# A change to a kernel

A Trainium2 kernel in Tile for eight cores. Each change is traced through the code before it is run; then its result is given, and at the end why.

## The inputs

From the reference program:

~~~python
D_MODEL = 1024
BATCH = 1
SEQ = 256
DEPTH = 2
POOL_WINDOWS = (2, 4, 8, 16)
N_POOL_GROUPS = 4
POOL_GROUP_DIM = 64
POOL_WIDTH = N_POOL_GROUPS * POOL_GROUP_DIM
DIFF_HEADS = 6
DIFF_HEAD_DIM = 64
DIFF_V_DIM = 2 * DIFF_HEAD_DIM
DIFF_QK = 2 * DIFF_HEADS * DIFF_HEAD_DIM
DIFF_WIDTH = DIFF_HEADS * DIFF_V_DIM
DIFF_QBLOCK = 128
CONV_CH = 256
CONV_WIDTH = 31
MOBA_HEADS = 6
MOBA_HEAD_DIM = 128
MOBA_WIDTH = MOBA_HEADS * MOBA_HEAD_DIM
MOBA_BLOCK = 256
MOBA_TOPK = 3
MOBA_QCHUNK = 16
MIX_WIDTH = POOL_WIDTH + DIFF_WIDTH
AB_IN = POOL_WIDTH + 2 * DIFF_QK + DIFF_WIDTH
CD_IN = 2 * CONV_CH + 3 * MOBA_WIDTH
D_FF = -(-8 * D_MODEL // (3 * 256)) * 256
N_AB = (DEPTH + 1) // 2
N_CD = DEPTH // 2
EPS = 1e-6
NEG = -1e30
kernel_name = "hybrid_pool_diffattn_conformer_moba_trunk"
_drawn_inputs = setup_float32
def setup_float32(seed: int = 0) -> dict:
    key = jax.random.key(0)
    ks = jax.random.split(key, 20)
    f32 = jnp.float32
    def nrm(k, shape, s):
        return jax.random.normal(k, shape, f32) * s
    return {
        "x": nrm(ks[0], (BATCH, SEQ, D_MODEL), 1.0),
        "norm_mix_g": 1.0 + nrm(ks[1], (DEPTH, D_MODEL), 0.02),
        "norm_ffn_g": 1.0 + nrm(ks[2], (DEPTH, D_MODEL), 0.02),
        "norm_final_g": 1.0 + nrm(ks[3], (D_MODEL,), 0.02),
        "ab_w_in": nrm(ks[4], (N_AB, D_MODEL, AB_IN), D_MODEL ** -0.5),
        "ab_w_out": nrm(ks[5], (N_AB, MIX_WIDTH, D_MODEL), MIX_WIDTH ** -0.5),
        "pool_w": nrm(ks[6], (N_AB, N_POOL_GROUPS, POOL_GROUP_DIM, POOL_GROUP_DIM), POOL_GROUP_DIM ** -0.5),
        "pool_scale": 1.0 + nrm(ks[7], (N_AB, POOL_WIDTH), 0.02),
        "diff_lambda": nrm(ks[8], (N_AB, 4, DIFF_HEAD_DIM), 0.1),
        "diff_subln_g": 1.0 + nrm(ks[9], (N_AB, DIFF_V_DIM), 0.02),
        "cd_w_in": nrm(ks[10], (N_CD, D_MODEL, CD_IN), D_MODEL ** -0.5),
        "cd_w_out": nrm(ks[11], (N_CD, MIX_WIDTH, D_MODEL), MIX_WIDTH ** -0.5),
        "conv_w": nrm(ks[12], (N_CD, CONV_WIDTH, CONV_CH), CONV_WIDTH ** -0.5),
        "conv_b": nrm(ks[13], (N_CD, CONV_CH), 0.02),
        "conv_ln_g": 1.0 + nrm(ks[14], (N_CD, CONV_CH), 0.02),
        "conv_ln_b": nrm(ks[15], (N_CD, CONV_CH), 0.02),
        "ffn_w_gate": nrm(ks[16], (DEPTH, D_MODEL, D_FF), D_MODEL ** -0.5),
        "ffn_w_up": nrm(ks[17], (DEPTH, D_MODEL, D_FF), D_MODEL ** -0.5),
        "ffn_w_down": nrm(ks[18], (DEPTH, D_FF, D_MODEL), D_FF ** -0.5),
    }
def setup_float32(seed=0):
    import zlib
    import numpy as np
    out = dict(_drawn_inputs(seed))
    spreads = {}
    factors = {'norm_ffn_g': 3.253,
     'norm_final_g': 3.013,
     'pool_scale': 7.182,
     'diff_subln_g': 3.933,
     'conv_b': 5.781,
     'conv_ln_g': 8.0,
     'conv_ln_b': 8.0}
    for name, (base, spread) in spreads.items():
        noise = np.random.default_rng([zlib.crc32(name.encode()), seed]).standard_normal(out[name].shape)
        drawn = base * np.exp(spread * noise) if base else spread * noise
        out[name] = __import__('jax').numpy.asarray(drawn.astype(out[name].dtype))
    for name, factor in factors.items():
        out[name] = (out[name] * factor).astype(out[name].dtype)
    return out
def setup_inputs():
    return {k: jnp.asarray(v).astype(jnp.bfloat16) for k, v in setup_float32(0).items()}
~~~

## The kernel

This version passes the check below. Parts that the changes do not touch are left out, as marked.

~~~python
import numpy as np
import ml_dtypes
import concourse.bass as bass
from concourse import mybir
AF = mybir.ActivationFunctionType
ALU = mybir.AluOpType
AX = mybir.AxisListType
BF = mybir.dt.bfloat16
F32 = mybir.dt.float32
ALL = ("core_a", "core_b", "hbm")
EPS = 1e-6
WINDOWS = (2, 4, 8, 16)
def input_shard_spec():
    return {
        "ab_w_out": (None, None, ALL),
        "cd_w_out": (None, None, ALL),
    }
def _bf(a):
    return np.ascontiguousarray(a.astype(ml_dtypes.bfloat16))
def _consts():
    i = np.arange(128)
    ident = np.eye(128, dtype=np.float32)
    mask = np.where(i[None, :] <= i[:, None], 0.0, -1e30).astype(np.float32)
    c1 = _bf(np.concatenate([ident, mask], axis=1))
    bands = []
    s, t = i[:, None], i[None, :]
    for w in WINDOWS:
        inside = ((t - s) >= 0) & ((t - s) < w)
        first = np.where(inside, 1.0 / np.minimum(t + 1, w), 0.0) - ident
        own = np.where(inside, 1.0 / w, 0.0) - ident
        prev = np.where((t + 128 - s) < w, 1.0 / w, 0.0)
        bands += [first, own, prev]
    cband = _bf(np.concatenate(bands, axis=1))
    p, m = np.arange(128)[:, None], np.arange(64)[None, :]
    tok = (p % 16) == (m // 4)
    sel = [tok & (m % 4 == c) for c in range(4)] + [tok & (p // 16 == 2 * (m % 4) + e) for e in (0, 1)]
    j = np.arange(64)
    same = (j[:, None] // 4 == j[None, :] // 4).astype(np.float32)
    spread = (np.arange(4)[:, None] == (j[None, :] % 4)).astype(np.float32)
    return dict(c1=c1, cband=cband, sel=_bf(np.concatenate(sel, axis=1).astype(np.float32)),
                same=np.ascontiguousarray(same), spread=_bf(spread))
LAND = 1.5
START = (3.5, 4.3)
LOADED = {"win0": (6.5, 9.0), "lam_r": (8.4, 0.0), "vr2": (9.0, 9.5), "bands": (0.0, 9.3), "pw": (0.0, 9.4), "xc": (9.5, 9.8)}
YIELD, AHEAD = 1.2, 40
AT = {"y0": (16.1, 20.9), "h0": (19.0, 24.9), "h0s": (19.1, 25.2), "r0": (28.6, 37.8),
      "n0": (31.3, 40.6), "n0s": (31.4, 41.0), "y1": (42.8, 56.1), "h1": (45.3, 58.6),
      "h1s": (45.8, 59.1), "r1": (54.5, 67.8)}
def kernel(tc, ins, outs):
    nc = tc.nc
    groups = [list(range(8))]
    pid = nc.partition_id()
    cst = {k: nc.inline_tensor(v, name="cst_" + k) for k, v in _consts().items()}
    x = ins["x"][0]
    out = outs[0][0]
    from contextlib import ExitStack
    with ExitStack() as es:
        pool = es.enter_context(tc.sbuf_pool(name="sbuf", bufs=1))
        psum = es.enter_context(tc.psum_pool(name="psum", bufs=1))
        names = ["y0", "h0", "r0", "n0", "y1", "h1"]
        land = {(n, X): pool.tile([128, 8, 128], BF, name=f"l_{n}_{X}") for n in names for X in (0, 1)}
        for X in (0, 1):
            land["o", X] = pool.tile([64, 8, 256], BF, name=f"l_o_{X}")
            land["e", X] = pool.tile([128, 128], BF, name=f"l_e_{X}")
            land["r1", X] = pool.tile([128, 1024], BF, name=f"l_r1_{X}")
            for n in ("h0", "n0", "h1"):
                land[n + "s", X] = pool.tile([128, 8, 1], F32, name=f"l_{n}s_{X}")
        land["first", 0] = pool.tile([128, 8, 1], F32, name="l_first")
        xt = [pool.tile([128, 1024], BF, name=f"x{X}") for X in (0, 1)]
        c1 = pool.tile([128, 256], BF, name="c1")
        vr = pool.tile([8, 128], BF, name="vr")
        nc.sync.dma_start(out=xt[0][:], in_=x[0:128, :])
        nc.scalar.dma_start(out=vr[:], in_=ins["norm_mix_g"][0].rearrange("(k p) -> k p", p=128))
        nc.scalar.dma_start(out=c1[:], in_=cst["c1"][:, :])
        nc.sync.dma_start(out=xt[1][:], in_=x[128:256, :])
        keys = list(land)
        with tc.collective(replica_groups=groups, shared_outs=[land[k][:] for k in keys], sems=len(keys)) as cc:
            sem = dict(zip(keys, cc.sems))
            order = {mybir.EngineType.PE, mybir.EngineType.Activation, mybir.EngineType.DVE, mybir.EngineType.Pool,
                     mybir.EngineType.SP}
            def prog(role):
                with tc.manual_schedule(engines=order):
                    _role(nc, cc, sem, land, pool, psum, ins, cst, xt, c1, vr, x, out, pid, role)
            with tc.If(pid >= 2) as a0:
                prog(2)
            with a0.Else():
                with tc.If(pid == 0) as a1:
                    prog(0)
                with a1.Else():
                    prog(1)
class _A:
    def __init__(self, ap, key):
        self.ap, self.key = ap, key
        self.dtype = ap.dtype
    @property
    def shape(self):
        return self.ap.shape
    def __getitem__(self, i):
        return _A(self.ap[i], self.key)
    def __getattr__(self, name):
        call = getattr(self.ap, name)
        return lambda *args, **kw: _A(call(*args, **kw), self.key)
def _raw(v):
    return v.ap if isinstance(v, _A) else v
class _Op:
    __slots__ = ("id", "eng", "dur", "reads", "writes", "emit", "est", "land", "mark")
class _Stream:
    def __init__(self, gen):
        self.gen, self.pend = gen, []
class _Sched:
    def __init__(self):
        self.free, self.wrote, self.read, self.sent = {}, {}, {}, {}
        self.cur, self.n = None, 0
        self.hop, self.again = {}, {}
        self.marks, self.recent, self.gates = [], [], 0
        self.touch = {}
        self.pe = self.fill = None
        self.share = 0.0
    def add(self, eng, dur, writes, reads, emit, land=None, mark=None):
        op = _Op()
        op.id, op.eng, op.dur, op.emit, op.land = self.n, eng, dur, emit, land
        self.n += 1
        op.mark = mark
        op.writes, op.reads = set(writes), set(reads) - set(writes)
        if self.cur is None:
            self.place(op)
        else:
            self.cur.pend.append(op)
            for k in op.writes | op.reads:
                self.touch.setdefault(k, []).append(op)
    def lag(self, a, b):
        if b == "send":
            return 0.0
        return self.again.get(a, 0.0) if a == b else self.hop.get(a, 0.0)
    def ready(self, op, wrote, read):
        t = 0.0
        for k in op.reads | op.writes:
            w = wrote.get(k)
            if w is not None and (w[1] != op.eng or k in op.reads):
                t = max(t, w[0] + self.lag(w[1], op.eng))
        for k in op.writes:
            for e, r in read.get(k, {}).items():
                if e != op.eng:
                    t = max(t, r + self.lag(e, op.eng))
        return t
    def note(self, op, end, wrote, read):
        for k in op.writes:
            wrote[k] = (end, op.eng)
            read[k] = {}
        for k in op.reads:
            read[k] = dict(read.get(k, {}))
            read[k][op.eng] = max(read[k].get(op.eng, 0.0), end)
    def landing(self, op, end):
        if op.land is None:
            return end
        return max(end + LAND, AT.get(op.land[0], (0, 0))[op.land[1]])
# ... lines 157 to 175 left out
    def blocked(self, op):
        for k in op.reads | op.writes:
            for o in self.touch[k]:
                if o.id >= op.id:
                    break
                if k in o.writes or k in op.writes:
                    return True
        return False
    @staticmethod
    def burst(ops, gap):
        end = ops[0].est
        for op in ops:
            if op.est > end + gap:
                break
            end = op.est + op.dur
        return end
    def fits(self, t, mine, first):
        end = self.burst(mine, 0.02)
        late = end - first[0].est
        return late <= YIELD * max(self.burst(first, end - t) - t, 0.0)
    def due(self, op, t, heads):
        if any(o.eng != "dma" for k in op.writes for o in self.touch[k]):
            return True
        return not any(t - 0.2 < o.est < t + op.dur for h in heads for o in h.get("send", ()))
    def run(self, gens, loader):
        streams = [_Stream(g) for g in gens] + [_Stream(None)]
        self.cur = streams[-1]
        for _ in loader:
            pass
        while True:
            for st in streams:
                while st.gen is not None and len(st.pend) < AHEAD:
                    self.cur, n = st, len(st.pend)
                    if next(st.gen, self) is self:
                        st.gen = None
                    if len(st.pend) == n:
                        break
                self.cur = None
            if not any(st.pend for st in streams):
                if all(st.gen is None for st in streams):
                    return
                continue
            wrote, read = dict(self.wrote), dict(self.read)
            heads, cands = [None] * len(streams), []
            for i, st in sorted(enumerate(streams), key=lambda s: s[1].gen is not None or s[0] < len(gens)):
                free, head = {}, {}
                for op in st.pend:
                    t = max(self.ready(op, wrote, read), free.get(op.eng, self.free.get(op.eng, 0.0)))
                    if op.eng == "send":
                        t = self.ready(op, wrote, read)
                    op.est = t
                    free[op.eng] = t + op.dur
                    self.note(op, t + op.dur + 1.5 if op.eng == "dma" else self.landing(op, t + op.dur), wrote, read)
                    if op.eng not in head:
                        head[op.eng] = []
                        if not self.blocked(op):
                            cands.append((t, i, op))
                    head[op.eng].append(op)
                heads[i] = head
            now = min((t for t, _, op in cands if op.eng != "dma"), default=0.0)
            for i, (t, j, op) in enumerate(cands):
                if op.eng == "dma":
                    op.est = max(t, now)
                    cands[i] = (op.est, j, op)
            cands.sort(key=lambda c: (c[0], c[2].eng != "dma", c[1]))
            pick = None
            for t, i, op in cands:
                if op.eng == "send" or (self.due(op, t, heads) if op.eng == "dma" else all(self.fits(t, heads[i][op.eng], h[op.eng]) for h in heads[:i] if op.eng in h)):
                    pick = (i, op)
                    break
            i, op = pick or cands[0][1:]
            streams[i].pend.remove(op)
            for k in op.reads | op.writes:
                self.touch[k].remove(op)
            self.place(op)
def _size(v):
    n = 1
    for d in v.shape[1:]:
        n *= d
    return n
class _Timed:
    def __init__(self, sched, eng, kind):
        self.sched, self.eng, self.kind = sched, eng, kind
    def cost(self, name, out, args, kw):
# ... lines 260 to 262 left out
        ins = [v for k, v in (*enumerate(args), *kw.items()) if isinstance(v, _A) and k != "accum_out"]
        big = [v for v in ins if _size(v) > 1]
        if self.kind == "ACT":
            return 0.052 + 0.00083 * n + 0.093 * (len(ins) - 1 + ("accum_out" in kw))
        if self.kind == "Pool":
            return 0.505 if kw.get("op") == ALU.pow else 0.05 + 0.002 * n
        if not ins:
            return 0.01 + 0.00104 * n
        if not big:
            return 0.07 + 0.06 * (len(ins) - (1 if name in ("tensor_scalar", "tensor_copy", "reciprocal") else 2) > 0)
        narrow = all(v.dtype == BF for v in ins[:1] + [out])
        psum = [v for v in big if str(v.key).startswith("bank")]
        per = 0.00104
        if name == "tensor_reduce":
            n = max(_size(v) for v in big)
        elif name in ("tensor_copy", "tensor_scalar"):
            if not any(v.dtype == F32 for v in psum):
                per = 0.00026 if narrow and not psum and name == "tensor_scalar" else 0.00052
        elif name == "tensor_tensor" and narrow and not psum and len(out.shape) == 2:
            per = 0.00052
        return 0.066 + per * n + 0.06 * (len(ins) - len(big))
    def __getattr__(self, name):
        call = getattr(self.eng, name)
        def timed(out, *args, **kw):
            dur = self.cost(name, out, args, kw)
            vals = [*args, *kw.values()]
            writes = [v.key for v in (out, kw.get("accum_out")) if v is not None]
            reads = [v.key for v in vals if isinstance(v, _A)]
            mark = None
            if not str(out.key).startswith("bank") and len(out.shape) == 2 and out.shape[1] >= 8:
                mark = out[0:1, 0:8]
            self.sched.add(self.eng, dur, writes, reads,
                           lambda: call(_raw(out), *map(_raw, args), **{k: _raw(v) for k, v in kw.items()}), mark=mark)
        return timed
def _role(nc, cc, sem, land, pool, psum, ins, cst, xt, c1, vr, x, out, pid, role):
    attn = role == 2
    ck = _Sched()
    PE = _Timed(ck, nc.tensor, "PE")
    ck.hop = {nc.tensor: 0.197, nc.vector: 0.16, nc.scalar: 0.16, nc.gpsimd: 0.07}
    ck.again = {nc.vector: 0.06}
    mm, T = PE.matmul, PE.transpose
    ck.pe = nc.tensor
    ck.free[nc.tensor] = 1.6 if attn else 8.7
    ck.free["dma"] = 13.0 if attn else 10.0
    act = _Timed(ck, nc.scalar, "ACT").activation
    V = _Timed(ck, nc.vector, "DVE")
    G = _Timed(ck, nc.gpsimd, "Pool")
    nc.scalar.preload_act_table_set("exp_and_others")
    def sb(shape, dtype, name):
        if name in LOADED:
            ck.wrote[name] = (LOADED[name][0 if attn else 1], None)
        return _A(pool.tile(shape, dtype, name=name), name)
    banks = [[_A(psum.tile([128, 512], F32, name=f"bank{X}{i}"), f"bank{X}{i}") for i in range((4, 3)[X])] for X in (0, 1)]
    turn = [0, 0]
    def acc(X):
        turn[X] = (turn[X] + 1) % (len(banks[X]) - 1)
        return banks[X][turn[X] + 1]
    def tr(X):
        return acc(X)[:].bitcast(BF)
    def st(X):
        return banks[X][0]
    xt = [_A(t, f"x{X}") for X, t in enumerate(xt)]
    for X in (0, 1):
        ck.wrote[f"x{X}"] = (START[X], None)
    c1, vr = _A(c1, "c1"), _A(vr, "vr")
    land = {k: _A(t, k) for k, t in land.items()}
    idle = psum.tile([128, 512], F32, name="idle")
    ident, mask = c1[:, 0:128], c1[:, 128:256]
    def own(src):
        return src[:, bass.ds(pid * 128, 128)] if attn else src[:, role * 128:(role + 1) * 128]
    def ld(dst, src):
        if isinstance(dst, _A) and ck.cur is None:
            nc.sync.dma_start(out=dst.ap, in_=src)
            return
        load = isinstance(dst, _A)
        def emit():
            if load and ck.marks:
                m = ck.marks[-1]
                ck.marks.clear()
                ck.gates += 1
                nc.sync.dma_start(out=pool.tile([1, 8], m.dtype, name=f"gate{ck.gates}")[:], in_=m.ap)
            nc.sync.dma_start(out=_raw(dst), in_=_raw(src))
        ck.add("dma", _size(dst) * 256 / 2e5 + 0.1 if load else 0.2, [dst.key] if load else [], [] if load else [src.key], emit)
    def rows(src, k0, k1):
        return src[k0 * 128:k1 * 128, :].rearrange("(k p) f -> p k f", p=128)
    w0, w1 = ins["ab_w_in"][0], ins["cd_w_in"][0]
    NW0 = 384 if attn else 128
    NW1 = 384 if attn else 512
    win = [sb([128, 8, NW0], BF, "win0"), sb([128, 8, NW1], BF, "win1")]
    def load_win(l, k0, k1, js=(0, 1, 2)):
        w = (w0, w1)[l]
        if not attn:
            ld(win[l][:, k0:k1, :], rows(w[:, role * 128:(role + 1) * 128] if l == 0 else w[:, 0:512], k0, k1))
            return
        base = (256, 512)[l]
        for j in js:
            ld(win[l][:, k0:k1, j * 128:(j + 1) * 128], rows(w[:, bass.ds(pid * 128 + (base + j * 768 - 256), 128)], k0, k1))
    wo = [sb([128, 8, 128], BF, f"wo{l}") for l in (0, 1)]
    NF = 384 if attn else 256
    if attn:
        first_unit = nc.s_assert_within(pid * 384 - 256, 512, 2432, skip_runtime_bounds_check_because="on cores 2 to 7 only")
    def hidden(j, n):
        return bass.ds(first_unit + j, n) if attn else slice(role * 256 + j, role * 256 + j + n)
    wg = [sb([128, 8, NF], BF, f"wg{l}") for l in (0, 1)]
    wu = [sb([128, 8, NF], BF, f"wu{l}") for l in (0, 1)]
    wd = [sb([128, NF // 128, 1024], BF, f"wd{l}") for l in (0, 1)]
    def load_wo(l):
        for k in (0, 4):
            ld(wo[l][:, k:k + 4, :], rows(ins[("ab_w_out", "cd_w_out")[l]][0], k, k + 4))
    def load_gu(t, name, l, k, n):
        ld(t[l][:, k:k + n, :], rows(ins[name][l][:, hidden(0, NF)], k, k + n))
    NV = 4 if attn else 74
    if attn:
        load_win(0, 0, 4, (0, 1))
        load_win(0, 4, 8, (0, 1))
        load_win(0, 0, 8, (2,))
    else:
        load_win(0, 0, 4)
        load_win(0, 4, 8)
    vr2 = sb([NV, 128], BF, "vr2")
    if attn:
        lam_r = sb([128, 256], BF, "lam_r")
        ld(lam_r[:], ins["diff_lambda"][0].flatten().partition_broadcast(128))
    else:
        bands = sb([128, 2, 3, 128], BF, "bands")
        ld(bands[:], cst["cband"][:, role * 768:(role + 1) * 768].rearrange("p (g k t) -> p g k t", g=2, k=3))
        pw = sb([128, 128], BF, "pw")
        G.memset(pw[:], 0.0)
        for g in (0, 1):
            ld(pw[g * 64:(g + 1) * 64, g * 64:(g + 1) * 64], ins["pool_w"][0, 2 * role + g])
        for r0, n in ((4, "pool_scale"), (6, "conv_b"), (8, "conv_ln_g"), (10, "conv_ln_b")):
            ld(vr2[r0:r0 + 2, :], ins[n][:, :].rearrange("a (k p) -> (a k) p", p=128))
        ld(vr2[12:74, :], ins["conv_w"][0].rearrange("a (k p) -> (a k) p", p=128))
    ld(vr2[0:1, :], own(ins["norm_ffn_g"][0:1, :]))
    ld(vr2[1:2, :], own(ins["norm_mix_g"][1:2, :]))
    ld(vr2[2:3, :], own(ins["norm_ffn_g"][1:2, :]))
    ld(vr2[3:4, :], ins["diff_subln_g"][:, :])
    xc = sb([128, 2, 128], BF, "xc")
    ld(xc[:], (x[:, bass.ds(pid * 128, 128)] if attn else x[:, role * 128:(role + 1) * 128]).rearrange("(k p) f -> p k f", p=128))
    load_wo(0)
    for k in (0, 4):
        load_gu(wg, "ffn_w_gate", 0, k, 4)
    sel = sb([128, 6, 64], BF, "sel")
    same = sb([64, 64], F32, "same")
    spread = sb([4, 64], BF, "spread")
    g4 = sb([4, 256], BF, "g4")
    ld(spread[:], cst["spread"][:, :])
    ld(g4[:], ins["norm_final_g"][:].rearrange("(c f) -> c f", f=256))
    def loader():
        for l in (0, 1):
            if l == 1:
                for k in range(0, 8, 4):
                    for j in range(3) if attn else (0,):
                        load_win(1, k, k + 4, (j,))
                        yield
                load_wo(1)
                yield
                for k in range(0, 8, 2):
                    load_gu(wg, "ffn_w_gate", 1, k, 2)
                    yield
            for k in range(0, 8, 2):
                load_gu(wu, "ffn_w_up", l, k, 2)
                yield
            for j in range(NF // 128):
                ld(wd[l][:, j, :], ins["ffn_w_down"][l][hidden(j * 128, 128), :])
                yield
        ld(same[:], cst["same"][:, :])
        ld(sel[:], cst["sel"][:, :].rearrange("p (c m) -> p c m", c=6))
        yield
    ones = sb([128, 128], BF, "ones")
# ... lines 433 to 438 left out
    vec = sb([128, 8], F32, "vec")
    vec2 = sb([128, NV], F32, "vec2")
    gf = sb([64, 256], F32, "gf")
    h = [sb([128, 128], F32, f"h{X}") for X in (0, 1)]
    if attn:
        qz = [sb([128, 2, 128], BF, f"qz{X}") for X in (0, 1)]
        for X in (0, 1):
            V.memset(qz[X][:], 0.0)
        gsub = sb([128, 1], F32, "gsub")
        nlam = sb([128, 1], F32, "nlam")
    else:
        diag = [sb([128, 36, 128], BF, "diag0"), sb([128, 26, 128], BF, "diag1")]
        wh = sb([128, 62], BF, "wh")
        centre = sb([128, 3, 128], BF, "centre")
        lnh = sb([128, 4], F32, "lnh")
        V.memset(centre[:], -1.0 / 256)
    def send(key, src, **pat):
        dst = land[key][:].ap
        def emit():
            inc = cc.remote_dma_broadcast_einops(dst, src.ap, remote_sem=sem[key], **pat)
            cc.wait_inc(sem[key], inc, acquire=[dst])
        ck.add("send", 0.0, [land[key].key], [src.key], emit, land=key)
    def gather(n, X, src):
        send((n, X), src, repeat="R p f -> S p R f")
    ck.fill = lambda: nc.tensor.matmul(idle[:], ones.ap[:], frow.ap[:], start=True, stop=True)
    def fill():
        ck.add(nc.tensor, 0.25, [], ["ones", "frow"], ck.fill)
    gather("first", 0, mhalf[:, 0:1])
    def powh(m, tag):
        yield
        r = sb([128, 1], F32, tag)
        G.tensor_tensor(r[:], m, mhalf[:], op=ALU.pow)
        yield
        return r
    def setup():
        if attn:
            for _ in range(5):
                fill()
        vp = tr(0)
        T(vp[:, 0:8], vr[:], ident[0:8, 0:8])
        V.tensor_copy(vec[:], vp[:, 0:8])
        V.tensor_copy(identf[:], ident)
        yield
        if attn:
            lp = sb([128, 2, 64], F32, "lp")
            lr = lam_r[:].rearrange("p (a b c) -> p a b c", a=2, b=2)
            V.tensor_tensor(lp[:], lr[:, :, 0, :], lr[:, :, 1, :], op=ALU.mult)
            ls = sb([128, 2], F32, "ls")
            V.tensor_reduce(ls[:], lp[:], axis=AX.X, op=ALU.add)
            le = sb([128, 2], F32, "le")
            act(le[:], ls[:], AF.Exp)
            V.scalar_tensor_tensor(nlam[:], le[:, 1:2], -0.2, le[:, 0:1], op0=ALU.add, op1=ALU.subtract)
    def setup2(X):
        vp = tr(X)
        T(vp[:, 0:NV], vr2[:], ident[0:NV, 0:NV])
        V.tensor_copy(vec2[:], vp[:, 0:NV])
        yield
        for i in (0, 1):
            xcp = tr(X)
            T(xcp[:, 0:128], xc[:, i, :], ident)
            act(h[i][:], xcp[:, 0:128], AF.Copy)
        if attn:
            V.tensor_scalar(gsub[:], vec2[:, 3:4], 0.8, None, op0=ALU.mult)
            return
        V.tensor_scalar(wh[:], vec2[:, 12:74], 0.5, None, op0=ALU.mult)
        V.tensor_scalar(centre[:, 1, :], ident, -1.0 / 256, None, op0=ALU.add)
        V.tensor_scalar(lnh[:], vec2[:, 8:12], 0.5, None, op0=ALU.mult)
    ready = []
    def diags():
        while not ready:
            yield
        def some(eng, j, n):
            d, o = (diag[0], 0) if j < 36 else (diag[1], 36)
            eng.tensor_tensor(d[:, j - o:j - o + n, :], ident.unsqueeze(1).to_broadcast([128, n, 128]),
                              wh[:, j:j + n].unsqueeze(2).to_broadcast([128, n, 128]), op=ALU.mult)
        for i in range(13):
            some(G, 36 + 2 * i, 2)
            if i < 12:
                some(V, 3 * i, 3)
            yield
    def gains():
        gp = acc(1)
        mm(gp[0:64, 0:256], spread[:], g4[:], start=True, stop=True)
        act(gf[:], gp[0:64, 0:256], AF.Copy)
        yield
    kT, vS, qTs = {}, {}, [None, None]
    xT, uS = [None, None], [None, None]
    first = ((64, 0), (0, 64))
    def publish(n, X, p, col, last=False):
        hg = sb([128, 128], BF, f"hg_{n}{X}")
        V.tensor_scalar(hg[:], p, vec2[:, col:col + 1], None, op0=ALU.mult)
        gather(n, X, hg[:])
        yield
        sq = sb([128, 128], BF, f"sq_{n}{X}")
        act(sq[:], p, AF.Square)
        yield
        ss = acc(X)
        mm(ss[:, 0:1], sq[:], ones[:, 0:1], start=True, stop=True)
        yield
        s1 = sb([128, 1], F32, f"ss_{n}{X}")
        V.tensor_copy(s1[:], ss[:, 0:1])
        gather(n + "s", X, s1[:])
        yield
        if last:
            hb = sb([128, 128], BF, f"hb{X}")
            act(hb[:], p, AF.Copy)
            yield
            t = tr(X)
            T(t[:, 0:128], hb[:], ident)
            yield
            hT = h[X] = sb([128, 128], BF, f"hT{X}")
            act(hT[:], t[:, 0:128], AF.Copy)
            send(("e", X), hT[:], rearrange="R (S t) f -> S (R t) f")
        else:
            V.tensor_copy(h[X][:], p)
    def half_rstd(n, X):
        j = sb([128, 8], F32, f"rj_{n}{X}")
        m = sb([128, 1], F32, f"rm_{n}{X}")
        V.tensor_scalar(j[:], land[n + "s", X][:].rearrange("p r b -> p (r b)"), 4.0 / 1024, 4.0 * EPS,
                        op0=ALU.mult, op1=ALU.add, accum_out=m[:])
        return (yield from powh(m[:], f"rr_{n}{X}"))
    def l0_pre(X):
# ... lines 561 to 577 left out
        return (yield from powh(m[:], f"xr{X}"))
    def qkv(X, src, l, rstd, qscale, kscale):
        w = win[l]
        p, pv = acc(X), acc(X)
# ... lines 582 to 614 left out
    def probs(X, subs, res):
# ... lines 616 to 630 left out
        for u in reversed(range(subs)):
            P = sb([128, nk], BF, f"P{subs}{u}{X}")
# ... lines 633 to 636 left out
    def transposed(a, X, tag):
        n = X + 1
        t = tr(X)
        for j in range(n):
            T(t[:, j * 128:(j + 1) * 128], a[:, j * 128:(j + 1) * 128], ident)
        yield
        o = sb([128, n, 128], BF, tag)
        V.tensor_copy(o[:].rearrange("p a b -> p (a b)"), t[:, 0:n * 128])
        yield
        return o
    def l0_attn(X):
# ... lines 648 to 687 left out
        yT = sb([128, 128], BF, f"yT0{X}")
        V.tensor_scalar(yT[:], t[:, 0:128], gsub[:], None, op0=ALU.mult)
        gather("y0", X, yT[:])
    def l0_pool(X):
        r = yield from l0_pre(X)
        if X == 0:
            yield from setup2(X)
            ready.append(True)
        p = acc(X)
        for k in range(8):
            mm(p[:, 0:128], xT[X][:, k, :], win[0][:, k, :], start=(k == 0), stop=(k == 7))
        yield
        u = uS[X] = sb([128, 128], BF, f"u{X}")
        V.tensor_scalar(u[:], p[:, 0:128], r[:], None, op0=ALU.mult)
        yield
        while uS[0] is None:
            yield
        dT = st(X)
        for g in (0, 1):
            cols = slice(g * 64, (g + 1) * 64)
            if X == 0:
                mm(dT[cols, 0:128], uS[0][:, cols], bands[:, g, 0, :], start=True, stop=True)
            else:
                mm(dT[cols, 0:128], uS[0][:, cols], bands[:, g, 2, :], start=True, stop=False)
                mm(dT[cols, 0:128], uS[1][:, cols], bands[:, g, 1, :], start=False, stop=True)
        yield
        d = sb([128, 128], BF, f"dT{X}")
        V.tensor_copy(d[:], dT[:, 0:128])
        yield
        yp = acc(X)
        mm(yp[:, 0:128], pw[:], d[:], start=True, stop=True)
        yield
        yT = sb([128, 128], BF, f"yT0{X}")
        V.tensor_scalar(yT[:], yp[:, 0:128], vec2[:, 4 + role:5 + role], None, op0=ALU.mult)
        gather("y0", X, yT[:])
        ck.share = 0.6
    def out_proj(X, l):
        p = st(X)
        mm(p[:, 0:128], identf[:], h[X][:], start=True, stop=False)
        Y = land[f"y{l}", X]
        for k in range(8):
            if l == 1 and X == 0 and k < 2:
                for i in (0, 1):
                    o = first[i][0]
                    mm(p[:, o:o + 64], wo[l][:, k, :], Y[:, i, k * 64:(k + 1) * 64], start=False, stop=False)
                continue
            if l == 1 and k < 2:
                rhs = Y[:, 0:2, k * 64:(k + 1) * 64]
                o = p[:, 0:128].rearrange("p (a b) -> p a b", a=2)
            else:
                rhs, o = Y[:, k, :], p[:, 0:128]
            mm(o, wo[l][:, k, :], rhs, start=False, stop=(k == 7))
        yield
        yield from publish(f"h{l}", X, p[:, 0:128], 0 if l == 0 else 2, last=(l == 1))
    def ffn(X, l):
        n = f"h{l}"
        H = land[n, X]
        g, u = acc(X), acc(X)
        for k in range(8):
            mm(g[:, 0:NF], H[:, k, :], wg[l][:, k, :], start=(k == 0), stop=(k == 7))
            if k % 4 == 3:
                yield
# ... lines 750 to 752 left out
        for k in range(8):
            mm(u[:, 0:NF], H[:, k, :], wu[l][:, k, :], start=(k == 0), stop=(k == 7))
            if k % 4 == 3:
                yield
        yield
        th = sb([128, NF], BF, f"th{l}{X}")
        act(th[:], g[:, 0:NF], AF.Tanh, scale=rh[:])
        yield
        us = sb([128, NF], BF, f"us{l}{X}")
        act(us[:], u[:, 0:NF], AF.Copy, scale=r2[:])
        yield
        w = sb([128, NF], BF, f"fw{l}{X}")
# ... lines 765 to 784 left out
        for half in (0, 1):
# ... lines 786 to 797 left out
            if half == 0:
                act(pf[:, 0:512], ps[0][:], AF.Copy)
                yield
        act(pf[:, 512:1024], ps[1][:], AF.Copy)
        if l == 0:
            send(("r0", X), part[:], rearrange="R p S f -> S p R f")
        else:
            send(("r1", X), pf, rearrange="R (S t) f -> S (R t) f")
    def reduce0(X):
        p = st(X)
        mm(p[:, 0:128], identf[:], h[X][:], start=True, stop=False)
        R = land["r0", X]
        for k in range(8):
            mm(p[:, 0:128], ident, R[:, k, :], start=False, stop=(k == 7))
        yield
        yield from publish("n0", X, p[:, 0:128], 1)
    def l1_attn(X):
        yield from qkv(X, land["n0", X], 1, half_rstd("n0", X), 128 ** -0.5, 2.0)
        res = []
        yield from probs(X, 1, res)
        ((P, sm),) = res
        ri = sb([128, 1], F32, f"ri1{X}")
        V.reciprocal(ri[:], sm[:])
        a = sb([128, 128 * (X + 1)], BF, f"a1{X}")
        V.tensor_scalar(a[:], P[:], ri[:], None, op0=ALU.mult)
        yield
        aT = yield from transposed(a, X, f"aT1{X}")
        o = st(X)
        for kt in range(X + 1):
            mm(o[:, 0:128], vS[1, kt][:], aT[:, kt, :], start=(kt == 0), stop=(kt == X))
        yield
        yT = sb([128, 128], BF, f"yT1{X}")
        V.tensor_copy(yT[:], o[:, 0:128])
        gather("y1", X, yT[:])
    cv = []
    def l1_conv(X):
        t0 = X * 128 + first[role][X]
        lo = t0 if (role, X) == (0, 1) else max(t0 - 30, 0)
        n = t0 + 64 - lo
        H = land["n0", X]
        ls = slice(lo - X * 128, lo - X * 128 + n)
        w = win[1]
        m = 64 if n == 64 else 128
        bp, up = acc(X), acc(X)
        for p, c in ((bp, 256), (up, 0)):
            for k in range(8):
                mm(p[0:m, 0:256], H[:, k, 0:m], w[:, k, c:c + 256], start=(k == 0), stop=(k == 7))
            yield
        r = yield from half_rstd("n0", X)
        th = sb([128, 256], BF, f"cth{X}")
        act(th[0:m, :], bp[0:m, 0:256], AF.Tanh, scale=r[0:m, :])
        yield
        ur = sb([128, 256], F32, f"cur{X}")
        V.tensor_scalar(ur[0:m, :], up[0:m, 0:256], r[0:m, :], 2.0, op0=ALU.mult, op1=ALU.mult)
        yield
        gl = sb([128, 256], BF, f"cgl{X}")
        V.scalar_tensor_tensor(gl[0:m, :], th[0:m, :], 1.0, ur[0:m, :], op0=ALU.add, op1=ALU.mult)
        yield
        gt = tr(X)
        for c in (0, 1):
            T(gt[:, c * m:(c + 1) * m], gl[0:m, c * 128:(c + 1) * 128], ident[0:m, 0:m])
        yield
        if role == 0:
            while X == 1 and not cv:
                yield
            if X == 0:
                cv.append(sb([128, 2, 158], BF, "chg"))
            hg, at, base = cv[0], lo - 34, t0 - 30 - 34
        else:
            hg, at, base = sb([128, 2, 94], BF, f"chg{X}"), 94 - n, 0
            if X == 0:
                V.memset(hg[:, :, 0:30], 0.0)
        V.tensor_copy(hg[:, :, at:at + n], gt[:, 0:2 * m].rearrange("p (c t) -> p c t", c=2)[:, :, m - n:m])
        yield
        cp = [acc(X), acc(X)]
        for c in (0, 1):
            for j in range(31):
                i = 2 * j + c
                mm(cp[c][:, 0:64], diag[i >= 36][:, i - 36 * (i >= 36), :], hg[:, c, base + j:base + j + 64], start=(j == 0), stop=(j == 30))
        yield
        cb = sb([128, 2, 64], BF, f"cb{X}")
        act(cb[:, 0, :], cp[0][:, 0:64], AF.Identity, bias=vec2[:, 6:7])
        yield
        V.tensor_scalar(cb[:, 1, :], cp[1][:, 0:64], vec2[:, 7:8], None, op0=ALU.add)
        yield
        dp = acc(X)
        for c in (0, 1):
            mm(dp[0:64, 0:256], cb[:, c, :], centre[:, 1 - c:3 - c, :].rearrange("p a b -> p (a b)"), start=(c == 0), stop=(c == 1))
        yield
        dq = sb([64, 256], BF, f"cdq{X}")
        va = sb([64, 1], F32, f"cva{X}")
        act(dq[:], dp[0:64, 0:256], AF.Square, accum_out=va[:])
        dS = sb([64, 256], F32, f"cdS{X}")
        act(dS[:], dp[0:64, 0:256], AF.Copy)
        yield
        vm = sb([64, 1], F32, f"cvm{X}")
        V.tensor_scalar(vm[:], va[:], 1.0 / 256, EPS, op0=ALU.mult, op1=ALU.add)
        yield
        rs = sb([64, 1], F32, f"crs{X}")
        G.tensor_tensor(rs[:], vm[:], mhalf[0:64, :], op=ALU.pow)
        yield
        ds = sb([64, 64], F32, f"cds{X}")
        V.tensor_scalar(ds[:], identf[0:64, 0:64], rs[:], None, op0=ALU.mult)
        yield
        zp = [st(X), acc(X)]
        for c in (0, 1):
            mm(zp[c][:, 0:64], dS[:, c * 128:(c + 1) * 128], ds[:], start=True, stop=True)
        yield
        tz = sb([128, 2, 64], F32, f"ctz{X}")
# ... lines 907 to 909 left out
        for c in (1, 0):
            V.tensor_scalar(zh[:, c, :], zp[c][:, 0:64], lnh[:, c:c + 1], lnh[:, 2 + c:3 + c], op0=ALU.mult, op1=ALU.add)
        yield
        yT = sb([128, 128], BF, f"yT1{X}")
        fl = lambda t: t[:].rearrange("p a b -> p (a b)")
        V.scalar_tensor_tensor(yT[:], fl(tz), 1.0, fl(zh), op0=ALU.add, op1=ALU.mult)
        gather("y1", X, yT[:])
    def final(X):
        R = land["r1", X]
        p = st(X)
        for c in range(4):
            mm(p[0:64, 0:256], sel[:, c, :], R[:, c * 256:(c + 1) * 256], start=(c == 0), stop=False)
        for e in (0, 1):
            mm(p[0:64, e * 128:(e + 1) * 128], sel[:, 4 + e, :], land["e", X][:], start=False, stop=(e == 1))
        yield
        sq = sb([64, 256], F32, f"zsq{X}")
        ss = sb([64, 1], F32, f"zss{X}")
        act(sq[:], p[0:64, 0:256], AF.Square, accum_out=ss[:])
        yield
        tot = acc(X)
        mm(tot[0:64, 0:1], same[:], ss[:], start=True, stop=True)
        yield
        m = sb([64, 1], F32, f"zm{X}")
        V.tensor_scalar(m[:], tot[0:64, 0:1], 1.0 / 1024, EPS, op0=ALU.mult, op1=ALU.add)
        yield
        r = sb([64, 1], F32, f"zr{X}")
        G.tensor_tensor(r[:], m[:], mhalf[0:64, :], op=ALU.pow)
        yield
        o = sb([64, 256], BF, f"o{X}")
        V.scalar_tensor_tensor(o[:], p[0:64, 0:256], r[:], gf[:], op0=ALU.mult, op1=ALU.mult)
        gather("o", X, o[:])
        if role == 0:
            ld(out[X * 128:(X + 1) * 128, :].flatten().rearrange("(R p f) -> p R f", R=8, p=64), land["o", X][:])
    def stream(X):
        yield from (l0_attn if attn else l0_pool)(X)
        yield from out_proj(X, 0)
        if X == 1:
            yield from gains()
        yield from ffn(X, 0)
        yield from reduce0(X)
        yield from (l1_attn if attn else l1_conv)(X)
        yield from out_proj(X, 1)
        yield from ffn(X, 1)
        yield from final(X)
    ck.run([setup(), stream(0), stream(1)] + ([] if attn else [diags()]), loader())
    import sys as _s; print("SENT", role, {f"{a}{b}": round(t+9,1) for (a,b),t in ck.sent.items()}, file=_s.stderr, flush=True)
~~~

## The check

Each version is built for the chip and then run in the instruction-level simulator with its race detector on. The run must end, and the outputs must be finite and agree with the reference within bounds. A version can fail by a data race, a semaphore race, a deadlock, NaN or inf, wrong values, a read of memory that it has not written, or a refusal by the build. The simulator fills memory that was never written with NaN and refuses most reads of bytes that still belong to an earlier tile. Tile gives a tile its slot at its first write; tiles of one tag take their slots in the order in which the code first writes them, while other ready work may be reordered; a deadlock over slots is found when the kernel is built.

## Change 1, to the kernel above

~~~diff
--- before.py
+++ after.py
@@ -34,18 +34,23 @@
     p, m = np.arange(128)[:, None], np.arange(64)[None, :]
     tok = (p % 16) == (m // 4)
     sel = [tok & (m % 4 == c) for c in range(4)] + [tok & (p // 16 == 2 * (m % 4) + e) for e in (0, 1)]
+    pick = np.zeros((2, 2, 128, 94), np.float32)
+    for j in range(94):
+        for r in (0, 1):
+            t = r * 64 + j - 30
+            pick[r, int(t < 0), t % 128, j] = 1.0
     j = np.arange(64)
     same = (j[:, None] // 4 == j[None, :] // 4).astype(np.float32)
     spread = (np.arange(4)[:, None] == (j[None, :] % 4)).astype(np.float32)
     return dict(c1=c1, cband=cband, sel=_bf(np.concatenate(sel, axis=1).astype(np.float32)),
-                same=np.ascontiguousarray(same), spread=_bf(spread))
+                pick=_bf(pick.transpose(2, 0, 1, 3).reshape(128, 376)), same=np.ascontiguousarray(same), spread=_bf(spread))
 LAND = 1.5
 START = (3.5, 4.3)
 LOADED = {"win0": (6.5, 9.0), "lam_r": (8.4, 0.0), "vr2": (9.0, 9.5), "bands": (0.0, 9.3), "pw": (0.0, 9.4), "xc": (9.5, 9.8)}
 YIELD, AHEAD = 1.2, 40
 AT = {"y0": (16.1, 20.9), "h0": (19.0, 24.9), "h0s": (19.1, 25.2), "r0": (28.6, 37.8),
-      "n0": (31.3, 40.6), "n0s": (31.4, 41.0), "y1": (42.8, 56.1), "h1": (45.3, 58.6),
-      "h1s": (45.8, 59.1), "r1": (54.5, 67.8)}
+      "n0": (31.3, 40.7), "n0s": (31.4, 41.0), "y1": (42.8, 56.2), "h1": (45.4, 58.7),
+      "h1s": (45.9, 59.1), "r1": (54.6, 67.9)}
 def kernel(tc, ins, outs):
     nc = tc.nc
     groups = [list(range(8))]
@@ -78,16 +83,13 @@
             sem = dict(zip(keys, cc.sems))
             order = {mybir.EngineType.PE, mybir.EngineType.Activation, mybir.EngineType.DVE, mybir.EngineType.Pool,
                      mybir.EngineType.SP}
-            def prog(role):
+            def prog(attn):
                 with tc.manual_schedule(engines=order):
-                    _role(nc, cc, sem, land, pool, psum, ins, cst, xt, c1, vr, x, out, pid, role)
-            with tc.If(pid >= 2) as a0:
-                prog(2)
-            with a0.Else():
-                with tc.If(pid == 0) as a1:
-                    prog(0)
-                with a1.Else():
-                    prog(1)
+                    _role(nc, cc, sem, land, pool, psum, ins, cst, xt, c1, vr, x, out, pid, attn)
+            with tc.If(pid >= 2) as arm:
+                prog(True)
+            with arm.Else():
+                prog(False)
 class _A:
     def __init__(self, ap, key):
         self.ap, self.key = ap, key
@@ -294,8 +296,9 @@
             self.sched.add(self.eng, dur, writes, reads,
                            lambda: call(_raw(out), *map(_raw, args), **{k: _raw(v) for k, v in kw.items()}), mark=mark)
         return timed
-def _role(nc, cc, sem, land, pool, psum, ins, cst, xt, c1, vr, x, out, pid, role):
-    attn = role == 2
+def _role(nc, cc, sem, land, pool, psum, ins, cst, xt, c1, vr, x, out, pid, attn):
+    if not attn:
+        pid = nc.s_assert_within(pid, 0, 1, skip_runtime_bounds_check_because="on cores 0 and 1 only")
     ck = _Sched()
     PE = _Timed(ck, nc.tensor, "PE")
     ck.hop = {nc.tensor: 0.197, nc.vector: 0.16, nc.scalar: 0.16, nc.gpsimd: 0.07}
@@ -329,7 +332,7 @@
     idle = psum.tile([128, 512], F32, name="idle")
     ident, mask = c1[:, 0:128], c1[:, 128:256]
     def own(src):
-        return src[:, bass.ds(pid * 128, 128)] if attn else src[:, role * 128:(role + 1) * 128]
+        return src[:, bass.ds(pid * 128, 128)]
     def ld(dst, src):
         if isinstance(dst, _A) and ck.cur is None:
             nc.sync.dma_start(out=dst.ap, in_=src)
@@ -352,7 +355,7 @@
     def load_win(l, k0, k1, js=(0, 1, 2)):
         w = (w0, w1)[l]
         if not attn:
-            ld(win[l][:, k0:k1, :], rows(w[:, role * 128:(role + 1) * 128] if l == 0 else w[:, 0:512], k0, k1))
+            ld(win[l][:, k0:k1, :], rows(own(w) if l == 0 else w[:, 0:512], k0, k1))
             return
         base = (256, 512)[l]
         for j in js:
@@ -361,8 +364,10 @@
     NF = 384 if attn else 256
     if attn:
         first_unit = nc.s_assert_within(pid * 384 - 256, 512, 2432, skip_runtime_bounds_check_because="on cores 2 to 7 only")
+    else:
+        first_unit = pid * 256
     def hidden(j, n):
-        return bass.ds(first_unit + j, n) if attn else slice(role * 256 + j, role * 256 + j + n)
+        return bass.ds(first_unit + j, n)
     wg = [sb([128, 8, NF], BF, f"wg{l}") for l in (0, 1)]
     wu = [sb([128, 8, NF], BF, f"wu{l}") for l in (0, 1)]
     wd = [sb([128, NF // 128, 1024], BF, f"wd{l}") for l in (0, 1)]
@@ -385,20 +390,22 @@
         ld(lam_r[:], ins["diff_lambda"][0].flatten().partition_broadcast(128))
     else:
         bands = sb([128, 2, 3, 128], BF, "bands")
-        ld(bands[:], cst["cband"][:, role * 768:(role + 1) * 768].rearrange("p (g k t) -> p g k t", g=2, k=3))
+        ld(bands[:], cst["cband"][:, bass.ds(pid * 768, 768)].rearrange("p (g k t) -> p g k t", g=2, k=3))
         pw = sb([128, 128], BF, "pw")
         G.memset(pw[:], 0.0)
         for g in (0, 1):
-            ld(pw[g * 64:(g + 1) * 64, g * 64:(g + 1) * 64], ins["pool_w"][0, 2 * role + g])
-        for r0, n in ((4, "pool_scale"), (6, "conv_b"), (8, "conv_ln_g"), (10, "conv_ln_b")):
+            ld(pw[g * 64:(g + 1) * 64, g * 64:(g + 1) * 64], ins["pool_w"][0][bass.ds(pid * 2 + g, 1)].rearrange("a b c -> (a b) c"))
+        for r0, n in ((6, "conv_b"), (8, "conv_ln_g"), (10, "conv_ln_b")):
             ld(vr2[r0:r0 + 2, :], ins[n][:, :].rearrange("a (k p) -> (a k) p", p=128))
+        for r0 in (4, 5):
+            ld(vr2[r0:r0 + 1, :], own(ins["pool_scale"]))
         ld(vr2[12:74, :], ins["conv_w"][0].rearrange("a (k p) -> (a k) p", p=128))
     ld(vr2[0:1, :], own(ins["norm_ffn_g"][0:1, :]))
     ld(vr2[1:2, :], own(ins["norm_mix_g"][1:2, :]))
     ld(vr2[2:3, :], own(ins["norm_ffn_g"][1:2, :]))
     ld(vr2[3:4, :], ins["diff_subln_g"][:, :])
     xc = sb([128, 2, 128], BF, "xc")
-    ld(xc[:], (x[:, bass.ds(pid * 128, 128)] if attn else x[:, role * 128:(role + 1) * 128]).rearrange("(k p) f -> p k f", p=128))
+    ld(xc[:], own(x).rearrange("(k p) f -> p k f", p=128))
     load_wo(0)
     for k in (0, 4):
         load_gu(wg, "ffn_w_gate", 0, k, 4)
@@ -447,6 +454,8 @@
         gsub = sb([128, 1], F32, "gsub")
         nlam = sb([128, 1], F32, "nlam")
     else:
+        pick = sb([128, 2, 94], BF, "pick")
+        ld(pick[:], cst["pick"][:, bass.ds(pid * 188, 188)].rearrange("p (a b) -> p a b", a=2))
         diag = [sb([128, 36, 128], BF, "diag0"), sb([128, 26, 128], BF, "diag1")]
         wh = sb([128, 62], BF, "wh")
         centre = sb([128, 3, 128], BF, "centre")
@@ -523,7 +532,6 @@
         yield
     kT, vS, qTs = {}, {}, [None, None]
     xT, uS = [None, None], [None, None]
-    first = ((64, 0), (0, 64))
     def publish(n, X, p, col, last=False):
         hg = sb([128, 128], BF, f"hg_{n}{X}")
         V.tensor_scalar(hg[:], p, vec2[:, col:col + 1], None, op0=ALU.mult)
@@ -718,7 +726,7 @@
         mm(yp[:, 0:128], pw[:], d[:], start=True, stop=True)
         yield
         yT = sb([128, 128], BF, f"yT0{X}")
-        V.tensor_scalar(yT[:], yp[:, 0:128], vec2[:, 4 + role:5 + role], None, op0=ALU.mult)
+        V.tensor_scalar(yT[:], yp[:, 0:128], vec2[:, 4:5], None, op0=ALU.mult)
         gather("y0", X, yT[:])
         ck.share = 0.6
     def out_proj(X, l):
@@ -726,11 +734,6 @@
         mm(p[:, 0:128], identf[:], h[X][:], start=True, stop=False)
         Y = land[f"y{l}", X]
         for k in range(8):
-            if l == 1 and X == 0 and k < 2:
-                for i in (0, 1):
-                    o = first[i][0]
-                    mm(p[:, o:o + 64], wo[l][:, k, :], Y[:, i, k * 64:(k + 1) * 64], start=False, stop=False)
-                continue
             if l == 1 and k < 2:
                 rhs = Y[:, 0:2, k * 64:(k + 1) * 64]
                 o = p[:, 0:128].rearrange("p (a b) -> p a b", a=2)
@@ -829,51 +832,41 @@
         yT = sb([128, 128], BF, f"yT1{X}")
         V.tensor_copy(yT[:], o[:, 0:128])
         gather("y1", X, yT[:])
-    cv = []
+    glu = []
     def l1_conv(X):
-        t0 = X * 128 + first[role][X]
-        lo = t0 if (role, X) == (0, 1) else max(t0 - 30, 0)
-        n = t0 + 64 - lo
         H = land["n0", X]
-        ls = slice(lo - X * 128, lo - X * 128 + n)
         w = win[1]
-        m = 64 if n == 64 else 128
         bp, up = acc(X), acc(X)
         for p, c in ((bp, 256), (up, 0)):
             for k in range(8):
-                mm(p[0:m, 0:256], H[:, k, 0:m], w[:, k, c:c + 256], start=(k == 0), stop=(k == 7))
+                mm(p[:, 0:256], H[:, k, :], w[:, k, c:c + 256], start=(k == 0), stop=(k == 7))
             yield
         r = yield from half_rstd("n0", X)
         th = sb([128, 256], BF, f"cth{X}")
-        act(th[0:m, :], bp[0:m, 0:256], AF.Tanh, scale=r[0:m, :])
+        act(th[:], bp[:, 0:256], AF.Tanh, scale=r[:])
         yield
         ur = sb([128, 256], F32, f"cur{X}")
-        V.tensor_scalar(ur[0:m, :], up[0:m, 0:256], r[0:m, :], 2.0, op0=ALU.mult, op1=ALU.mult)
+        V.tensor_scalar(ur[:], up[:, 0:256], r[:], 2.0, op0=ALU.mult, op1=ALU.mult)
         yield
         gl = sb([128, 256], BF, f"cgl{X}")
-        V.scalar_tensor_tensor(gl[0:m, :], th[0:m, :], 1.0, ur[0:m, :], op0=ALU.add, op1=ALU.mult)
-        yield
-        gt = tr(X)
+        V.scalar_tensor_tensor(gl[:], th[:], 1.0, ur[:], op0=ALU.add, op1=ALU.mult)
+        yield
+        while len(glu) < X:
+            yield
+        glu.append(gl)
+        gt = acc(X)
         for c in (0, 1):
-            T(gt[:, c * m:(c + 1) * m], gl[0:m, c * 128:(c + 1) * 128], ident[0:m, 0:m])
-        yield
-        if role == 0:
-            while X == 1 and not cv:
-                yield
-            if X == 0:
-                cv.append(sb([128, 2, 158], BF, "chg"))
-            hg, at, base = cv[0], lo - 34, t0 - 30 - 34
-        else:
-            hg, at, base = sb([128, 2, 94], BF, f"chg{X}"), 94 - n, 0
-            if X == 0:
-                V.memset(hg[:, :, 0:30], 0.0)
-        V.tensor_copy(hg[:, :, at:at + n], gt[:, 0:2 * m].rearrange("p (c t) -> p c t", c=2)[:, :, m - n:m])
+            for i in range(X, -1, -1):
+                mm(gt[:, c * 94:(c + 1) * 94], glu[i][:, c * 128:(c + 1) * 128], pick[:, X - i, :], start=(i == X), stop=(i == 0))
+        yield
+        hg = sb([128, 2, 94], BF, f"chg{X}")
+        V.tensor_copy(hg[:].rearrange("p a b -> p (a b)"), gt[:, 0:188])
         yield
         cp = [acc(X), acc(X)]
         for c in (0, 1):
             for j in range(31):
                 i = 2 * j + c
-                mm(cp[c][:, 0:64], diag[i >= 36][:, i - 36 * (i >= 36), :], hg[:, c, base + j:base + j + 64], start=(j == 0), stop=(j == 30))
+                mm(cp[c][:, 0:64], diag[i >= 36][:, i - 36 * (i >= 36), :], hg[:, c, j:j + 64], start=(j == 0), stop=(j == 30))
         yield
         cb = sb([128, 2, 64], BF, f"cb{X}")
         act(cb[:, 0, :], cp[0][:, 0:64], AF.Identity, bias=vec2[:, 6:7])
@@ -938,7 +931,7 @@
         o = sb([64, 256], BF, f"o{X}")
         V.scalar_tensor_tensor(o[:], p[0:64, 0:256], r[:], gf[:], op0=ALU.mult, op1=ALU.mult)
         gather("o", X, o[:])
-        if role == 0:
+        if not attn:
             ld(out[X * 128:(X + 1) * 128, :].flatten().rearrange("(R p f) -> p R f", R=8, p=64), land["o", X][:])
     def stream(X):
         yield from (l0_attn if attn else l0_pool)(X)
@@ -952,4 +945,4 @@
         yield from ffn(X, 1)
         yield from final(X)
     ck.run([setup(), stream(0), stream(1)] + ([] if attn else [diags()]), loader())
-    import sys as _s; print("SENT", role, {f"{a}{b}": round(t+9,1) for (a,b),t in ck.sent.items()}, file=_s.stderr, flush=True)
+    import sys as _s; print("SENT", 2 if attn else 0, {f"{a}{b}": round(t+9,1) for (a,b),t in ck.sent.items()}, file=_s.stderr, flush=True)
~~~

### Trace

1. The hunks, in order:
   - `_consts`: new constant `pick`, [128, 376] bf16.
   - `AT`: four rows of arrival estimates change by 0.1.
   - `kernel`: three arms become two, `prog(True)` for pid >= 2 and `prog(False)` for the rest.
   - `_role`: takes `attn`; the other arm narrows `pid` to 0..1.
   - `own`, `load_win`, `hidden`, `bands`, `pw`, `xc`: static `role` slices become `bass.ds` slices on `pid`.
   - `vr2`: rows 4 and 5 both come from `own(ins["pool_scale"])`; `l0_pool` reads `vec2[:, 4:5]`.
   - New SBUF tile `pick`, [128, 2, 94].
   - `out_proj`: the special case for l == 1, X == 0 is removed, and `first` with it.
   - `l1_conv`: full 128-token tiles; the transposes become selecting matmuls into `gt = acc(X)`; list `glu`; one `chg{X}` per tile; the memset goes.
   - `final`: the output DMA is issued on cores 0 and 1.
   - The print line.

2. Does `pick` select the right tokens? `t = r * 64 + j - 30`, and `pick[r, int(t < 0), t % 128, j] = 1.0`.
   - r=0: j=0 gives t=-30, plane 1, row 98; j=29 gives t=-1, plane 1, row 127; j=30 gives plane 0, row 0; j=93 gives row 63.
   - r=1: j=0 gives t=34, plane 0; j=93 gives t=127. Plane 1 is all zero.
   - The transpose (2, 0, 1, 3) yields [128, r, plane, 94], so a core's part is 2*94 = 188 columns at pid*188. The load takes `bass.ds(pid * 188, 188)`, at most 188+188 = 376, which is in bounds.

3. The selecting matmuls: `mm(gt[:, c * 94:(c + 1) * 94], glu[i][:, c * 128:(c + 1) * 128], pick[:, X - i, :], start=(i == X), stop=(i == 0))`.
   - Contraction runs over 128 tokens, with 128 channels out and 94 columns. Both operands are bf16 in SBUF and the output is fp32 PSUM.
   - X=0: i=0 only, plane 0, start and stop both true. For r=0 the columns 0..29 are exact zeros, which replaces the removed memset.
   - X=1: i=1 with plane 0 starts; i=0 with plane 1 adds the 30 tokens before the tile. For r=1 it adds zeros.
   - Could NaN enter through 0 * garbage? `gl` is written over all 128 rows from `th[:]` and `ur[:]`, which come from `bp[:, 0:256]` and `up[:, 0:256]`, whose matmuls use all of `H[:, k, :]`. `half_rstd` returns a [128, 1] tile. Every row has been written.

4. Do the two c groups in one bank spoil each other? The Trainium skill's PSUM page says a starting matmul clears the bits of the whole bank, not the data. Group c=0 has issued its stop before c=1 starts: all these operations write the same bank key, and `blocked` holds any later toucher behind an earlier writer. The c=0 sums stay as data, and nothing accumulates onto them afterwards. The size is 188*4 = 752 bytes, under 2 KiB.

5. Bank turns: `tr(X)` also called `acc(X)`, so the number of turns is unchanged. With X=1 there are two rotating banks: say bp=1, up=2, gt=1, cp=(2, 1).
   - gt overwrites bp after the Tanh has read it, because `gl` needs `th`.
   - cp[1] shares gt's bank, and the copy into `hg` precedes it with that bank as a read key. The write is therefore held behind the read, and Tile's own tracking orders the engines.

6. Can `while len(glu) < X: yield` hang the build, or let a read pass its write?
   - X=0 never waits. X=1 waits for length 1, and stream 0 appends `cgl0` without needing anything from stream 1's convolution. A yield that adds no operation leaves the inner loop by `if len(st.pend) == n: break`, while pending operations of other streams are still picked.
   - The order of appends is forced, so glu[0] is tile 0. The write of `cgl0` was added before the append, so its id is smaller than that of stream 1's reader. `blocked` then keeps the reader from placement before the writer. The engine queues get an order consistent with the data.

7. The convolution itself: `hg[:, c, j:j + 64]`, j from 0 to 30, ends at 94, the tile's width. Column j+q holds token t0-30+j+q with t0 = X*128 + r*64. The removed code used the same alignment, with `at = 94 - n`. The copy fills all 188 elements of `chg{X}`; PSUM to SBUF on VectorE is legal. Its output is now two-dimensional and so may become a gate source: `out[0:1, 0:8]` lies inside the written tile.

8. Does the receiver agree with the new token split? `gather("y1", X, yT[:])` places core r's (c, 64) block in slot r. `rhs = Y[:, 0:2, k * 64:(k + 1) * 64]` goes to `o` viewed as (a=2, b=64), so core 0 fills tokens 0..63 and core 1 fills 64..127, for both X. Formerly `first[0][0] = 64` swapped them for X=0; writer and reader are changed together, and both arms run the same `out_proj`. Agreed.

9. The `pid` slices on cores 0 and 1.
   - `first_unit = pid * 256`: with NF=256 the hidden units are 0..511, and the other cores start at 2*384-256 = 512.
   - `cband`: 12 blocks of 128 make 1536 columns, and pid*768 + 768 <= 1536.
   - `pool_w`: pid*2+g is at most 3 of 4; `"a b c -> (a b) c"` gives [64, 64], matching the `pw` quarter.
   - `pool_scale`: [1, 128] at pid*128. Column 4 of `vec2` is that core's own scale, which replaces `4 + role`.
   - `vr2` rows 0..3, 4, 5, 6..11 and 12..73 are all written, so the 74-row transpose reads nothing unwritten.

10. The load of `pick` runs while `ck.cur is None`, so `ld` issues it at once on the sync queue; Tile orders the later matmuls behind it. Space: `pick` adds 376 bytes, while the 632-byte `chg` disappears. No growth.

11. Names: printed uses of `role` and `first` are all replaced; `ls`, `lo`, `m`, `base` and `cv` go together with their readers. In `_consts`, `t` and `j` are rebound only after their earlier use, and `j = np.arange(64)` follows the loop. The omitted lines of `l1_conv`, `ffn`, `l0_pre` and others cannot be examined for a leftover name.

12. Both cores now execute `ld(out[...], land["o", X][:])`. Core 1's `land["o", X]` is filled by the same broadcast, and its `send` already carried `cc.wait_inc(..., acquire=[dst])`, so the read is covered there. If `out` were one memory shared by the cores, two equal unordered writes would meet. The printed code takes `outs[0][0]` per program and previously left it unwritten on seven cores, which fits one output per core, but no line states it.

13. Semaphores: every core still makes one `send` per key, with the same keys and patterns. Merging two arms changes neither counts nor waits. The `AT` edits feed estimates only; `landing` affects placement, and dependencies come from keys.

14. Weighing: selection, token layout, accumulation and bounds all close by number. The riskiest new access is stream 1's read of `cgl0`, closed by `while len(glu) < X` together with the id test in `blocked`. What remains is the second writer of `out` and the builder's acceptance of the narrowed `pid` slices, neither shown to fail. The version is expected to pass.

Verdict before the run: it passes the check (chance of passing: 86 in 100).

### Result

The version passed the check.

## Why change 1 passed

A near version produced NaN or inf:

~~~text
concourse.bass_interp.WorkerFailure: Worker process crashed during simulation: 1 (exit code 1), 2 (exit code 1)
Worker 1 raised bass_rust.NonfiniteError: bank02_1030 has 128 nan elements, 1.3513513513513513%
(The other workers' errors are in this exception's `raised`, and on stderr.)
~~~

From that version to this one:

~~~diff
--- before.py
+++ after.py
@@ -398,5 +398,6 @@
         for r0, n in ((6, "conv_b"), (8, "conv_ln_g"), (10, "conv_ln_b")):
             ld(vr2[r0:r0 + 2, :], ins[n][:, :].rearrange("a (k p) -> (a k) p", p=128))
-        ld(vr2[4:5, :], own(ins["pool_scale"]))
+        for r0 in (4, 5):
+            ld(vr2[r0:r0 + 1, :], own(ins["pool_scale"]))
         ld(vr2[12:74, :], ins["conv_w"][0].rearrange("a (k p) -> (a k) p", p=128))
     ld(vr2[0:1, :], own(ins["norm_ffn_g"][0:1, :]))
~~~

The place that broke in the near version was row 5 of `vr2`. The old load filled rows 4 and 5 from the 256-wide `pool_scale`. Now each core needs only its own 128 values, and `l0_pool` reads `vec2[:, 4:5]`. No printed line uses column 5 of `vec2` any more, so row 5 looks dispensable.

It is not: `T(vp[:, 0:NV], vr2[:], ident[0:NV, 0:NV])` reads all 74 rows, and `V.tensor_copy(vec2[:], vp[:, 0:NV])` reads all 74 columns. The loop `for r0 in (4, 5)` writes `own(ins["pool_scale"])` into both rows, so every byte read is finite.

The near version loaded row 4 only and stopped with `bank02_1030 has 128 nan elements, 1.3513513513513513%`. That share makes the total 9472 = 128 x 74, which is the shape of `vp[:, 0:NV]`; 128 NaN elements are one column, the transposed row 5. The two added lines, in place of the one removed, are the only difference between the versions. The message names the bank and not the row; the row follows from the count and the differing lines.

The deciding rule is the check's: memory never written holds NaN, and a version can fail by NaN or by a read of memory that it has not written. The near version was stopped for NaN in the bank, although no printed line uses column 5 of `vec2`.

On a chip. No chip run of this version is shown, and a pass in the simulator leaves that open.

The trace in hindsight. Step 9 decided it: rows 0..3, 4, 5, 6..11 and 12..73 are all written, so the 74-row transpose reads nothing unwritten. Step 14 nevertheless named the read of `cgl0` as the riskiest access.

Step 1 is false in "four rows of arrival estimates": five entries change, `n0`, `y1`, `h1`, `h1s` and `r1`. Step 7 is false in part in "with `at = 94 - n`": that stood only in the arm for core 1, while core 0 used `lo - 34` in a 158-wide tile; the token alignment claimed is right.

The pass settles, for the simulator, the doubts of steps 12 and 14: the second core's write of `out` and the narrowed `pid` slices. Step 11 left names in omitted lines open; the build accepted them.

To carry over. When merging per-core arms turns a two-row load into one core's own row, check that every row a whole-tile transpose reads is still written, even a row whose column nothing uses later.
